# A change to a kernel

A Trainium2 kernel in Tile. Each change is traced through the code before it is run; then its result is given, and at the end why.

## The inputs

From the reference program:

~~~python
D_MODEL = 1024
BATCH = 1
SEQ = 128
DEPTH = 1
DEC_BATCH = 1
DEC_SEQ = 1024
PAST_LEN = 128
GRID_W = 64
NH_M = 4
DH_M = D_MODEL // NH_M
D_MLSTM = NH_M * DH_M
CHUNK = 64
N_Q = 8
N_KV = 2
G_Q = N_Q // N_KV
DH_A = 128
D_ATT_Q = N_Q * DH_A
D_ATT_KV = N_KV * DH_A
N_FREQ = DH_A // 4
ROPE_BASE = 10000.0
D_FF = 4 * D_MODEL
Q_BLOCK = 128
EPS = 1e-6
ALPHA = (2 * DEPTH) ** 0.25
BETA = (8 * DEPTH) ** -0.25
SPLITS = (D_MLSTM, D_MLSTM, D_MLSTM, D_MLSTM, 4 * NH_M, D_ATT_Q, D_ATT_KV, D_ATT_KV, D_MODEL, D_MODEL)
D_IN = sum(SPLITS)
kernel_name = 'hybrid_mlstm_gqa_dit_step'
_first_inputs = setup_inputs
_narrow_inputs = setup_inputs
~~~

The reference program's inputs, by name, type and shape:

~~~text
x_prompt: float32 [1, 128, 1024]
x_sample: float32 [1, 1024, 1024]
cache_k: float32 [1, 1, 128, 2, 128]
cache_v: float32 [1, 1, 128, 2, 128]
state_C: float32 [1, 1, 2, 4, 256, 256]
state_n: float32 [1, 1, 2, 4, 256]
state_m: float32 [1, 1, 2, 4]
c: float32 [1, 1024]
c_ctx: float32 [1024]
w_mod: float32 [1, 1024, 6144]
b_mod: float32 [1, 6144]
w_in: float32 [1, 1024, 7696]
b_gates: float32 [1, 16]
mlstm_norm_g: float32 [1, 1024]
q_norm_g: float32 [1, 128]
k_norm_g: float32 [1, 128]
w_bm: float32 [1, 1024, 1024]
w_ba: float32 [1, 1024, 1024]
w_out: float32 [1, 1024, 1024]
ln1_g: float32 [1, 1024]
ln1_b: float32 [1, 1024]
w_up: float32 [1, 1024, 4096]
w_down: float32 [1, 4096, 1024]
ln2_g: float32 [1, 1024]
ln2_b: float32 [1, 1024]
~~~

## The kernel

This version passes the check below. Parts that the changes do not touch are left out, as marked.

~~~python
from contextlib import ExitStack
import numpy as np
import concourse.bass as bass
import concourse.tile as tile
from concourse import mybir
from concourse._compat import with_exitstack
F32 = mybir.dt.float32
F32R = mybir.dt.float32r
AF = mybir.ActivationFunctionType
ALU = mybir.AluOpType
AX = mybir.AxisListType
D = 1024
KT = 8
NT = 9
NS = 8
TB = 384
NTB = 3
NH = 4
DH = 256
DFF = 4096
EPS = 1e-6
ALPHA = 2.0 ** 0.25
NEG = -1e30
RESERVE = 26.0
PRIME = 8
QM, KM, VM, OM, GT, QA, KA, VA, GM, GA = 0, 1024, 2048, 3072, 4096, 4112, 5136, 5392, 5648, 6672
@with_exitstack
def hybrid_step_kernel(
    ctx: ExitStack,
    tc: tile.TileContext,
    x_prompt, x_sample, cache_k, cache_v, state_C, state_n, state_m, c, c_ctx,
    w_mod, b_mod, w_in, b_gates, mlstm_norm_g, q_norm_g, k_norm_g, w_bm, w_ba, w_out,
    ln1_g, ln1_b, w_up, w_down, ln2_g, ln2_b,
    k_ident, k_sel, k_mask, k_cos, k_sin,
    y_prompt, y_sample, o_ck, o_cv, o_C, o_n, o_m,
):
    nc = tc.nc
    PSUM = bass.MemoryType.PSUM
    w_mod, w_in, w_bm, w_ba, w_out, w_up, w_down = (
        a[0] for a in (w_mod, w_in, w_bm, w_ba, w_out, w_up, w_down)
    )
    def pool(stack, name, bufs=1, **kw):
        return stack.enter_context(tc.tile_pool(name=name, bufs=bufs, reuse_waits="tile", **kw))
    def f(ap):
        return ap.bitcast(F32)
    cst = pool(ctx, "cst")
    tp = pool(ctx, "tp", 6)
    wp = pool(ctx, "wp", 4)
    rp = pool(ctx, "rp", 2)
    dr = pool(ctx, "dr", 1, space=bass.MemoryType.DRAM)
    def load(out, in_):
        nc.sync.dma_start(out=out, in_=in_)
    def store(out, in_):
        nc.sync.dma_start(out=out, in_=in_)
    def split(hi, lo, src):
        nc.scalar.activation(out=hi, in_=src, func=AF.Copy)
        nc.vector.tensor_tensor(out=lo, in0=src, in1=f(hi), op=ALU.subtract)
    def mm3(out, terms, start=True, stop=True):
        n = len(terms)
        for i, ((ah, al), (bh, bl)) in enumerate(terms):
            nc.tensor.matmul(out, lhsT=ah, rhs=bh, start=start and i == 0, stop=False)
            nc.tensor.matmul(out, lhsT=ah, rhs=bl, start=False, stop=False)
            nc.tensor.matmul(out, lhsT=al, rhs=bh, start=False, stop=stop and i == n - 1)
    def mm3g(out, terms, step, cost):
        n = len(terms)
        for i in range(0, n, step):
            mm3(out, terms[i:i + step], i == 0, i + step >= n)
            yield cost * step * 3
    def wslot(views, shape, wpool=None, tag="w"):
        raw = rp.tile([128, 1024], F32, tag="raw", name="raw")
        rv = raw[:].rearrange("p (k n) -> p k n", n=shape)
        for c0, ap in views:
            load(rv[:, :, c0:c0 + ap.shape[2]], ap)
        wpool = wpool or wp
        hi = wpool.tile([128, 1024], F32R, tag=tag + "h", name="wh")
        lo = wpool.tile([128, 1024], F32R, tag=tag + "l", name="wl")
        split(hi[:], lo[:], raw[:])
        return hi[:].rearrange("p (k n) -> p k n", n=shape), lo[:].rearrange("p (k n) -> p k n", n=shape)
    def kview(w):
        return w.rearrange("(k p) n -> p k n", p=128)
    def w_token(w, cols):
        v = kview(w)
        slots = []
        for q in range(4):
            views, c0 = [], 0
            for a, n in cols:
                views.append((c0, v[:, 2 * q:2 * q + 2, a:a + n]))
                c0 += n
            slots.append(wslot(views, 512))
        return [(slots[k // 2][0][:, k % 2, :], slots[k // 2][1][:, k % 2, :]) for k in range(KT)]
    def w_pair(w, a):
        v = kview(w)
        slots = [wslot([(0, v[:, 4 * q:4 * q + 4, a:a + 256])], 256) for q in range(2)]
        return [[(slots[k // 4][0][:, k % 4, 128 * m:128 * m + 128],
                  slots[k // 4][1][:, k % 4, 128 * m:128 * m + 128]) for k in range(KT)] for m in range(2)]
    def t_alloc():
        hi = tp.tile([128, KT, TB], F32R, tag="t", name="th")
        lo = tp.tile([128, KT, TB], F32R, tag="t", name="tl")
        return hi, lo
    def t_cols(t, k, s):
        o = (s % 3) * 128
        return t[0][:, k, o:o + 128], t[1][:, k, o:o + 128]
    ident = cst.tile([128, 128], F32, name="ident")
    sel = cst.tile([128, 2], F32, name="sel")
    mask = cst.tile([128, 2, 128], F32, name="mask")
    modT = cst.tile([128, 48, 2], F32, name="modT")
    sc1p = cst.tile([128, 8, 2], F32, name="sc1p")
    sc2p = cst.tile([128, 8, 2], F32, name="sc2p")
    bmT = cst.tile([128, 48], F32, name="bmT")
    silu = cst.tile([128, KT, 32], F32, name="silu")
    mg = cst.tile([128, 8], F32, name="mg")
    gq = cst.tile([128, 128], F32, name="gq")
    gk = cst.tile([128, 128], F32, name="gk")
    tmA = cst.tile([128, NT, 4, 4], F32, name="tmA")
    tmW = cst.tile([128, NT, 2, 4], F32, name="tmW")
    dec = cst.tile([128, 2, 4, NT], F32, name="dec")
    mhalf = cst.tile([128, 4], F32, name="mhalf")
    nc.gpsimd.memset(mhalf[:], -0.5)
    gmod = dr.tile([2, 2, 1024], F32, name="gmod")
    def mod_finish(n, ps, mmt, psx, tagx, brow, half=None):
# ... lines 121 to 124 left out
        if n // 2 in (2, 5):
            row = psx.tile([128, 512], F32, tag=tagx, name="modrow")
# ... lines 127 to 129 left out
        else:
            nb = w // 128
            b0 = a // 128
            mt = psx.tile([128, 4, 2], F32, tag=tagx, name="modt")
# ... lines 134 to 139 left out
    def xrow(s):
        return x_sample[0, 128 * s:128 * s + 128, :] if s < NS else x_prompt[0]
    st1 = ctx.enter_context(ExitStack())
    stg_ = ctx.enter_context(ExitStack())
    stf = ctx.enter_context(ExitStack())
    psg = pool(stg_, "psg", 2, space=PSUM, side="right")
    fmp = pool(stf, "fmp", 3, side="right")
    ps1 = pool(st1, "ps1", 1, space=PSUM)
    sts = st1.enter_context(ExitStack())
    stgs = [pool(sts, "stg", 2)]
    def gtile(shape=(128, 512)):
        return psg.tile(list(shape), F32, tag="g", name="g")
    def ttile(shape):
        return ps1.tile(list(shape), F32, tag="t", bufs=1, name="pt")
    def modulate(dst, s, srct, scp, sh0, tt):
        g = 0 if s < NS else 1
        for b in range(2):
            pt = tt([128, 4, 128])
            for j in range(4):
                k = 4 * b + j
                nc.tensor.transpose(pt[:, j, :], srct[:, k * 128:k * 128 + 128], ident[:])
            for j in range(4):
                k = 4 * b + j
                if b:
                    nc.scalar.activation(out=dst[:, k, :], in_=pt[:, j, :], func=AF.Identity,
                                         bias=modT[:, sh0 + k, g:g + 1], scale=scp[:, k, g:g + 1])
                else:
                    nc.vector.tensor_scalar(dst[:, k, :], pt[:, j, :], scp[:, k, g:g + 1],
                                            modT[:, sh0 + k, g:g + 1], ALU.mult, ALU.add)
    rot = [0]
    def ctile(shape):
        tag, bufs = (("kv", 2), ("t", 1), ("kv", 2))[rot[0] % 3]
        rot[0] += 1
        return ps1.tile(list(shape), F32, tag=tag, bufs=bufs, name="pc")
    kvd = [[dr.tile([128, 514], F32, name=f"kvd{h}_{s}") for s in range(NT)] for h in range(NH)]
    qd = [[dr.tile([128, 2, TB], F32, name=f"qd{h}_{b}") for b in range(NTB)] for h in range(NH)]
    hmd = [[dr.tile([128, 2, 128], F32, name=f"hmd{h}_{s}") for s in range(NT)] for h in range(NH)]
    ud = dr.tile([2, 2, 4, 1152], F32, name="ud")
    dd = dr.tile([2, 4, NT], F32, name="dd")
    qTd = [[dr.tile([128, 4, 128], F32, name=f"qTd{j}_{s}") for s in range(NT)] for j in range(2)]
    kTd = [dr.tile([128, 2, 128], F32, name=f"kTd{s}") for s in range(NT)]
    vd = [dr.tile([128, 256], F32, name=f"vd{s}") for s in range(NT)]
    gad = {nm: [[dr.tile([128, 2, TB], F32, name=f"{nm}{p}_{b}") for b in range(NTB)] for p in range(4)]
           for nm in ("om", "gm", "ga")}
    pad = [[dr.tile([128, 2, TB], F32, name=f"pa{p}_{b}") for b in range(NTB)] for p in range(4)]
    x1d = [dr.tile([128, D], F32, name=f"x1d{s}") for s in range(NT)]
    bsd = [[dr.tile([128, 2, 258], F32, name=f"bs{h}_{s}") for s in range(NS)] for h in range(NH)]
    C512, C384 = 0.2135, 0.16
    def proj_kv(h):
        w = w_token(w_in, [(KM + 256 * h, 256), (VM + 256 * h, 256)])
        yield 0
        for s in range(NT):
            g = gtile()
            yield from mm3g(g[:], [(t_cols(hT[s // 3], k, s), w[k]) for k in range(KT)], 2, C512)
            kv = stgs[-1].tile([128, 514], F32, tag="kv", name="kvs")
            nc.vector.tensor_copy(out=kv[:, 0:512], in_=g[:])
            nc.gpsimd.memset(kv[:, 512:513], 1.0)
            nc.gpsimd.memset(kv[:, 513:514], 0.0)
            store(kvd[h][s][:], kv[:])
    def proj_pair(a, dst):
        w = w_pair(w_in, a)
        yield 0
        for b in range(NTB):
            for m in range(2):
                g = gtile()
                yield from mm3g(g[:, 0:TB], [(w[m][k], (hT[b][0][:, k, :], hT[b][1][:, k, :])) for k in range(KT)], 2, C384)
                st = fmp.tile([128, TB], F32, tag="fm", name="fm")
                nc.vector.tensor_copy(out=st[:], in_=g[:, 0:TB])
                store(dst[b][:, m, :], st[:])
    def mod_late(n, half):
        a = 512 * n + 256 * half
        ps = gtile((128, 256))
        for q in range(2):
            raw = rp.tile([128, 1024], F32, tag="raw", name="raw")
            rv = raw[:].rearrange("p (k n) -> p k n", n=256)
            load(rv, wm[:, 4 * q:4 * q + 4, a:a + 256])
            for k in range(4):
                nc.tensor.matmul(ps[32 * k:32 * k + 32, :], lhsT=silu[:, 4 * q + k, :], rhs=rv[:, k, :], start=q == 0, stop=q == 1)
            yield 0.5
        brow = None
        if n // 2 in (2, 5):
            brow = stgs[-1].tile([128, 514], F32, tag="kv", name="brow")[0:2, 0:256]
            load(brow, b_mod[0, a:a + 256].partition_broadcast(2))
        mmt = stgs[-1].tile([128, 514], F32, tag="kv", name="mmt")[:, 0:256]
        nc.vector.tensor_copy(out=mmt, in_=ps[:])
        yield 0
        yield 0
        mod_finish(n, None, mmt, ps1, "t", brow, half)
    def run(gen):
        for _ in gen:
            pass
    hT = [t_alloc() for _ in range(NTB)]
    gw = ctx.enter_context(ExitStack())
    gwp = pool(gw, "gwp", 1)
    wgr = gwp.tile([128, KT, 16], F32, name="wgr")
    wgh = gwp.tile([128, KT, 4, 32], F32R, name="wgh")
    wgl = gwp.tile([128, KT, 4, 32], F32R, name="wgl")
    IG = gwp.tile([36, 1152], F32, name="IG")
    FF = gwp.tile([36, 1152], F32, name="FF")
    bg = gwp.tile([128, 1], F32, name="bg")
    m0 = gwp.tile([36, 1], F32, name="m0")
# ... lines 241 to 244 left out
    def gate_mm(g, b, ks, start, stop):
        mm3(g[:, 0:TB], [((wgh[:, k, :, :].rearrange("p g r -> p (g r)"), wgl[:, k, :, :].rearrange("p g r -> p (g r)")),
                          (hT[b][0][:, k, :], hT[b][1][:, k, :])) for k in ks], start, stop)
    with ExitStack() as s0:
        p0 = pool(s0, "p0", 1)
        cT = p0.tile([128, KT, 2], F32, name="cT")
        load(cT[:, :, 0:1], c.rearrange("b (p k) -> p k b", k=KT))
        load(cT[:, :, 1:2], c_ctx.rearrange("(p k o) -> p k o", k=KT, o=1))
        sg = p0.tile([128, KT, 2], F32, name="sg")
        nc.scalar.activation(out=sg[:], in_=cT[:], func=AF.Sigmoid)
        nc.vector.tensor_tensor(out=silu[:, :, 0:2], in0=cT[:], in1=sg[:], op=ALU.mult)
        bml = p0.tile([48, 128], F32, name="bml")
        def mod_load(n, q):
            ch = p0.tile([128, 4, 512], F32, tag="ch", bufs=4, name="ch")
            load(ch[:], wm[:, 4 * q:4 * q + 4, 512 * n:512 * n + 512])
            return ch
        def mod_mm(n, chs):
            ps = ps1.tile([128, 512], F32, tag="kv", bufs=2, name="pm")
            for q in range(2):
                for k in range(4):
                    nc.tensor.matmul(ps[32 * k:32 * k + 32, :], lhsT=silu[:, 4 * q + k, :], rhs=chs[q][:, k, :],
                                     start=q == 0, stop=q == 1)
            mmt = p0.tile([128, 4, 128], F32, tag="hf", bufs=2, name="mmt")[:].rearrange("p a b -> p (a b)")
            mod_finish(n, ps, mmt, ps1, "t", None)
# ... lines 269 to 274 left out
        for j, src in enumerate((0, 8, 4, 12)):
# ... lines 276 to 284 left out
        wz = p0.tile([128, D], F32, tag="xt", bufs=2, name="wz")[:].rearrange("p (k j r) -> p k j r", k=KT, j=4)
        nc.gpsimd.memset(wz, 0.0)
        for j, src in enumerate((0, 8, 4, 12)):
            nc.gpsimd.tensor_copy(out=wz[:, :, j, 0:4], in_=wgr[:, :, src:src + 4])
        split(wgh[:], wgl[:], wz)
        xT = p0.tile([128, 4, 1152], F32, name="xT")
        for s in range(NT):
            g = 0 if s < NS else 1
            o = (s % 3) * 128
            if s % 2:
                xt = p0.tile([128, D], F32, tag="xt", bufs=2, name="xt")
            else:
                xt = rp.tile([128, D], F32, tag="raw", name="xt")
# ... lines 298 to 302 left out
            hf = p0.tile([128, 4, 128], F32, tag="hf", bufs=2, name="hf")
# ... lines 304 to 317 left out
        go = ps1.tile([128, 2, 512], F32, tag="o", bufs=1, name="go")
        gs = ps1.tile([128, 512], F32, tag="s", bufs=1, name="gs")
# ... lines 320 to 326 left out
        for b in range(NTB):
            cuts = ((0, TB, 0),) if b < 2 else ((0, 256, 0), (256, TB, 1))
            for k in range(4, KT):
                hf = p0.tile([128, 4, 128], F32, tag="hf", bufs=2, name="hf")[:].rearrange("p a b -> p (a b)")
# ... lines 331 to 345 left out
    with ExitStack() as sg_:
        gp = pool(sg_, "gp", 1)
        T1 = gp.tile([36, 1152], F32, name="T1")
        BB = gp.tile([36, 1152], F32, name="BB")
        MM = gp.tile([36, 1152], F32, name="MM")
        MI = gp.tile([36, NT], F32, name="MI")
        K1 = gp.tile([128, 1152], F32, name="K1")
        K2 = gp.tile([64, 1152], F32, name="K2")
        UW = gp.tile([36, 2, 1152], F32, name="UW")
# ... lines 355 to 371 left out
        def cv(ap):
            return ap.rearrange("p (c t) -> p c t", t=128)
# ... lines 374 to 385 left out
        for d in range(2):
            store(o_m[0, 0, d].rearrange("(p o) -> p o", o=1), MM[32 * d:32 * d + 4, 1151:1152])
        def nat(dst, r, op):
            op(dst[r:r + 4, :], slice(0, 4), slice(0, 1152))
        def rows(src, dst, r0, op):
            op(dst[r0:r0 + 4], src[0:4, :])
            op(dst[r0 + 32:r0 + 36, 0:1024][:, ::-1], src[32:36, 0:1024])
            op(dst[r0 + 32:r0 + 36, 1024:1152][:, ::-1], src[32:36, 1024:1152])
        def ex(scale):
            return lambda o, i: nc.scalar.activation(out=o, in_=i, func=AF.Exp, scale=scale)
        nc.vector.tensor_tensor(out=cv(T1[:]), in0=cv(BB[:]), in1=MI[:].unsqueeze(2).to_broadcast([36, NT, 128]), op=ALU.add)
        rows(T1, UW[:, 1, :], 0, ex(1.0))
        decs = gp.tile([36, NT], F32, name="decs")
# ... lines 399 to 426 left out
    def mt(shape, tag, bufs=1, dt_=F32):
        return mp.tile(list(shape), dt_, tag=tag, bufs=bufs, name=tag)
    def load_kv(h, s):
        kv = mt([128, 514], "kvt", 2)
        load(kv[:], kvd[h][s][:])
        vh, vl = mt([128, 258], "vh", 2, F32R), mt([128, 258], "vl", 2, F32R)
        split(vh[:], vl[:], kv[:, 256:514])
        return kv, (vh, vl)
    def kv_update(kv, v, h, s, d):
        wk = mt([128, 256], "wk")
        nc.vector.tensor_scalar(wk[:], kv[:, 0:256], tmW[:, s, d, h:h + 1], None, ALU.mult)
        wh, wl = mt([128, 256], "wkh", 2, F32R), mt([128, 256], "wkl", 2, F32R)
        split(wh[:], wl[:], wk[:])
        out = []
        for m in range(2):
            ps = ps1.tile([128, 512], F32, tag="kv", bufs=2, name="kvp")
            sl = slice(128 * m, 128 * m + 128)
            mm3(ps[:, 0:258], [((wh[:, sl], wl[:, sl]), (v[0][:], v[1][:]))])
            out.append(ps)
        return out
    def load_state(dst, h, d):
        load(dst[:, :, 0:256], state_C[0, 0, d, h].rearrange("(k p) e -> p k e", p=128))
        load(dst[:, :, 256:257], state_n[0, 0, d, h].rearrange("(k p o) -> p k o", p=128, o=1))
        nc.gpsimd.memset(dst[:, :, 257:258], 0.0)
    def mlstm(h):
        cur = mt([128, 2, 258], "st", 3)
# ... lines 453 to 466 left out
        qts = {}
        def first(s):
            if s % 3 == 0:
                qt = mt([128, 2, TB], "qt", 2)
# ... lines 471 to 486 left out
        def finish_h(s, hs):
            pt = ttile([128, 2, 128])
            for m in range(2):
                nc.tensor.transpose(pt[:, m, :], hs[:, 128 * m:128 * m + 128], ident[:])
            ho = mt([128, 2, 128], "ho", 2)
            for m in range(2):
                nc.scalar.activation(out=ho[:, m, :], in_=pt[:, m, :], func=AF.Copy, scale=mg[:, 2 * h + m:2 * h + m + 1])
            store(hmd[h][s][:], ho[:])
# ... lines 495 to 497 left out
        for s in range(NT):
# ... lines 499 to 502 left out
            sp = ps1.tile([128, 512], F32, tag="s", bufs=1, name="sp")
# ... lines 504 to 528 left out
            op = ps1.tile([128, 2, 512], F32, tag="o", bufs=1, name="op")
# ... lines 530 to 569 left out
        yield 1
    def qk_prep(ps, nh, gain, s, dst, cache_out=None):
        n = nh * 128
        xq = mt([128, 4, 128], "xq", 4)
# ... lines 574 to 585 left out
        if s < NS:
# ... lines 587 to 597 left out
            nc.vector.tensor_tensor(out=xq, in0=xq, in1=tt, op=ALU.add)
        def fin():
            pt = ttile([128, 4, 128])
            for i in range(nh):
                nc.tensor.transpose(pt[:, i, :], xq[:, i, :], ident[:])
            qs = mt([128, 4, 128], "qs")
            nc.scalar.activation(out=qs[:, 0:nh, :], in_=pt[:, 0:nh, :], func=AF.Copy)
            store(dst, qs[:, 0:nh, :])
        return fin
    def tok_prep(cols, each):
        w = w_token(w_in, [(cols, 512)])
        yield 0
        fin = []
# ... lines 611 to 619 left out
    def proj_q(j):
        yield from tok_prep(QA + 512 * j, lambda g, s: qk_prep(g, 4, gq, s, qTd[j][s][:]))
    def kva(g, s):
        va = mt([128, 256], "va", 1)
        nc.scalar.activation(out=va[:], in_=g[:, 256:512], func=AF.Copy)
        store(vd[s][:], va[:])
        if s == NS:
            store(o_cv[0, 0].rearrange("t h d -> t (h d)"), va[:])
        return qk_prep(g, 2, gk, s, kTd[s][:], o_ck[0, 0] if s == NS else None)
    FT, FP = 9 * 24 * C512, 6 * 24 * C384
# ... lines 630 to 633 left out
        jobs = []
# ... lines 635 to 637 left out
        for nm, a in (("om", OM), ("gm", GM), ("ga", GA)):
# ... lines 639 to 665 left out
    left = [6 * FT + 15 * FP - RESERVE]
    def pull(t):
        while t > 0:
            x = next(fill, None)
            if x is None:
                return
            t -= x
            left[0] -= x
# ... lines 674 to 677 left out
        for _ in mlstm(h):
# ... lines 679 to 685 left out
    def at(shape, tag, bufs=1, dt_=F32):
        return ap_.tile(list(shape), dt_, tag=tag, bufs=bufs, name=tag)
    def t2(shape):
        return psg.tile(list(shape), F32, tag="g", name="t2")
    KH = at([128, 2, 1152], "kh", 1, F32R)
    KL = at([128, 2, 1152], "kl", 1, F32R)
    VH = at([128, NT, 256], "vh", 1, F32R)
    VL = at([128, NT, 256], "vl", 1, F32R)
    def prologue():
# ... lines 695 to 723 left out
        pkv.extend([wp.tile([128, 1024], F32R, tag="wh", name="pkh"), wp.tile([128, 1024], F32R, tag="wl", name="pkl")])
        split(pkv[0][:, 0:512], pkv[1][:, 0:512], pf[:, 0:512])
    pkv = []
    def gsplit(hi, lo, src):
        nc.gpsimd.tensor_copy(out=hi, in_=src)
        nc.gpsimd.tensor_tensor(out=lo, in0=src, in1=f(hi), op=ALU.subtract)
    def haT_out(hq, c0, pv):
        done_, n = 0, pv.shape[1]
        while done_ < n:
            b, o = divmod(c0 + done_, TB)
            w = min(n - done_, TB - o)
            split(haT[b][0][:, hq, o:o + w], haT[b][1][:, hq, o:o + w], pv[:, done_:done_ + w])
            done_ += w
    def load_q(hq, s0, n):
        q = at([128, 2, 128], "qf", 2)
        for i in range(n):
            load(q[:, i, :], qTd[hq // 4][s0 + i][:, hq % 4, :])
        return q
    qblk, pblk, pexp = {}, {}, {}
    units = [(b, hq, i) for b in range(4) for hq in range(8) for i in range(2)]
    def att_s(u):
# ... lines 745 to 751 left out
        sa = ps2.tile([128, 2, 512], F32, tag="sa", bufs=2, name="sa")
        sb = ps2.tile([128, 512], F32, tag="sb", bufs=1, name="sb")
# ... lines 754 to 757 left out
        nm = at([128, 2], "nm", 3)
# ... lines 759 to 770 left out
    def att_t(u, g):
        b, hq, i = units[u]
        if i == 0:
            pblk[u // 2, g] = (at([128, 3, 256], "ph", 6, F32R), at([128, 3, 256], "pl", 6, F32R))
        hi, lo = pblk[u // 2, g]
        pt = t2([128, 3, 128])
        for k in range(3):
            kt = 3 * g + k
            nc.tensor.transpose(pt[:, k, :], pexp[u][:, kt * 128:kt * 128 + 128], ident[:])
        split(hi[:, :, i * 128:i * 128 + 128], lo[:, :, i * 128:i * 128 + 128], pt[:])
    def att_v(n):
        b, hq, _ = units[2 * n]
        j = hq // 4
        pv = ps2.tile([128, 512], F32, tag="v", bufs=1, name="pv")
        for kt in range(NT):
            hi, lo = pblk[n, kt // 3]
            sl = slice(128 * j, 128 * j + 128)
            mm3(pv[:, 0:256], [((VH[:, kt, sl], VL[:, kt, sl]), (hi[:, kt % 3, :], lo[:, kt % 3, :]))], kt == 0, kt == NT - 1)
            yield
        haT_out(hq, 256 * b, pv[:, 0:256])
        yield
    def att_prompt(j):
        raw = rp.tile([128, 1024], F32, tag="raw", name="pq")
        qf, pe = raw[:, 0:512], raw[:, 512:1024]
        load(qf, qTd[j][NS][:].rearrange("p h t -> p (h t)"))
        qh = wp.tile([128, 1024], F32R, tag="wh", name="pqh")[:, 0:512]
        ql = wp.tile([128, 1024], F32R, tag="wl", name="pql")[:, 0:512]
# ... lines 798 to 803 left out
        nm = at([128, 4], "pnm", 2)
# ... lines 805 to 816 left out
        hi, lo = pkv[0][:, 512:1024], pkv[1][:, 512:1024]
# ... lines 818 to 820 left out
        v0 = 256 + 128 * j
        mm3(pv[:].rearrange("p h t -> p (h t)"), [((pkv[0][:, v0:v0 + 128], pkv[1][:, v0:v0 + 128]), (hi, lo))])
        split(haT[2][0][:, 4 * j:4 * j + 4, 256:TB], haT[2][1][:, 4 * j:4 * j + 4, 256:TB], pv[:])
        yield
    def prompt_all():
        for j in range(2):
            yield from att_prompt(j)
    def step(gen, n):
        for _ in range(n):
            if gen is not None:
                next(gen, None)
    for t in prologue():
        pull(t)
# ... lines 834 to 836 left out
    run(fill)
    stf.close()
    haT.extend(t_alloc() for _ in range(NTB))
    pr = prompt_all()
    NU = len(units)
    gv = None
    for u in range(NU):
        last = u % 2
        step(gv, last)
        att_t(u, 0)
        if u + 2 < NU:
            att_s(u + 2)
        step(gv, 1 + last)
        att_t(u, 1)
        step(gv, 1)
        att_t(u, 2)
        step(gv, 10 if last else 3)
        step(pr, 1)
        if last:
            gv = att_v(u // 2)
    step(gv, 20)
    step(pr, 40)
    stg_.close()
    st2.close()
    st3r = ctx.enter_context(ExitStack())
    st3 = ctx.enter_context(ExitStack())
    ps3t = pool(st3r, "ps3t", 2, space=PSUM, side="right")
    dp = pool(st3r, "dp", 1, side="right")
    ps3 = pool(st3, "ps3", 4, space=PSUM)
    xw = pool(st3, "xw", 4)
    t2x = pool(st3, "t2x", 2)
    def dt_(shape, tag, bufs=1, ty=F32):
        return dp.tile(list(shape), ty, tag=tag, bufs=bufs, name=tag)
    def g3t(shape=(128, 512)):
        return ps3.tile(list(shape), F32, tag="g", name="g3")
    def t3(shape):
        return ps3t.tile(list(shape), F32, tag="t", name="t3")
    def resident(w, feature, qs=range(8)):
        v = kview(w)
        out = []
        for q in qs:
            wpl = wp if q < 4 else xw
            if feature:
                p, half = q // 2, q % 2
                out.append(wslot([(0, v[:, 4 * half:4 * half + 4, 256 * p:256 * p + 256])], 256, wpl))
            else:
                half, kq = q // 4, q % 4
                out.append(wslot([(0, v[:, 2 * kq:2 * kq + 2, 512 * half:512 * half + 512])], 512, wpl))
        return out
    def feat(ws, m, k):
        hi, lo = ws[2 * (m // 2) + k // 4]
        c0 = 128 * (m % 2)
        return hi[:, k % 4, c0:c0 + 128], lo[:, k % 4, c0:c0 + 128]
    def make_hmo(b, t, hs=range(NH)):
        for h in hs:
            om = dt_([128, 2, TB], "m", 8)
            hm = dt_([128, 2, TB], "m", 8)
            load(om[:], gad["om"][h][b][:])
            for i in range(3):
                load(hm[:, :, 128 * i:128 * i + 128], hmd[h][3 * b + i][:])
            nc.scalar.activation(out=om[:], in_=om[:], func=AF.Sigmoid)
            nc.vector.tensor_tensor(out=om[:], in0=om[:], in1=hm[:], op=ALU.mult)
            split(t[0][:, 2 * h:2 * h + 2, :], t[1][:, 2 * h:2 * h + 2, :], om[:])
    def x_alloc():
        return (t2x.tile([128, KT, TB], F32R, tag="x", name="xh"), t2x.tile([128, KT, TB], F32R, tag="x", name="xl"))
    wba = resident(w_ba, True)
    wbm = []
    hmo = [x_alloc()]
    for p in range(4):
        for b in range(NTB):
            ga = dt_([128, 2, TB], "m", 8)
            load(ga[:], gad["ga"][p][b][:])
            nc.scalar.activation(out=ga[:], in_=ga[:], func=AF.Sigmoid)
            for m in range(2):
                g = g3t()
                mm3(g[:, 0:TB], [(feat(wba, 2 * p + m, k), (haT[b][0][:, k, :], haT[b][1][:, k, :])) for k in range(KT)])
                nc.vector.tensor_tensor(out=ga[:, m, :], in0=g[:, 0:TB], in1=ga[:, m, :], op=ALU.mult)
            store(pad[p][b][:], ga[:])
        wbm += resident(w_bm, True, (2 * p, 2 * p + 1))
        make_hmo(0, hmo[0], (p,))
    hmo += [t_alloc(), t_alloc()]
    mrg = [t_alloc(), x_alloc(), t_alloc()]
    for b in range(NTB):
        mg_ = mrg[b]
        for p in range(4):
            gm = dt_([128, 2, TB], "m", 8)
            load(gm[:], gad["gm"][p][b][:])
            nc.scalar.activation(out=gm[:], in_=gm[:], func=AF.Sigmoid)
            pa = dt_([128, 2, TB], "m", 8)
            load(pa[:], pad[p][b][:])
            for m in range(2):
                g = g3t()
                mm3(g[:, 0:TB], [(feat(wbm, 2 * p + m, k), (hmo[b][0][:, k, :], hmo[b][1][:, k, :])) for k in range(KT)])
                nc.vector.tensor_tensor(out=gm[:, m, :], in0=g[:, 0:TB], in1=gm[:, m, :], op=ALU.mult)
                nc.vector.tensor_tensor(out=gm[:, m, :], in0=gm[:, m, :], in1=pa[:, m, :], op=ALU.add)
                split(mg_[0][:, 2 * p + m, :], mg_[1][:, 2 * p + m, :], gm[:, m, :])
            if b + 1 < NTB:
                make_hmo(b + 1, hmo[b + 1], (p,))
    def ln_stats(st, mk):
        mv = mk([128, 2], "bmv", 2)
        nc.vector.bn_aggr(out=mv[:], in_=st[:].rearrange("p a b -> p (a b)"))
        rs = mk([128, 1], "brs", 2)
        nc.gpsimd.tensor_scalar(rs[:], mv[:, 1:2], EPS, None, ALU.add)
        nc.gpsimd.tensor_tensor(out=rs[:], in0=rs[:], in1=mhalf[:, 0:1], op=ALU.pow)
        return mv, rs
    def layer_norm(y, mk, gain, bias):
        st = mk([128, 2, 6], "bst", 2)
        for i in range(2):
            nc.vector.bn_stats(out=st[:, i, :], in_=y[:, 512 * i:512 * i + 512])
        mv, rs = ln_stats(st, mk)
        nc.vector.tensor_scalar(y, y, mv[:, 0:1], rs[:], ALU.subtract, ALU.mult)
        nc.gpsimd.tensor_tensor(out=y, in0=y, in1=gain, op=ALU.mult)
        nc.vector.tensor_tensor(out=y, in0=y, in1=bias, op=ALU.add)
    x1s = []
    def modulate2(s):
        if s % 3 == 0:
            h2T.append(t_alloc())
        hf = dt_([128, KT, 128], "m", 8)
        modulate(hf, s, x1s[s], sc2p, 24, t3)
        o = (s % 3) * 128
        split(h2T[s // 3][0][:, :, o:o + 128], h2T[s // 3][1][:, :, o:o + 128], hf[:])
    wo = resident(w_out, False)
    l1g = dt_([128, D], "m", 8)
    l1b = dt_([128, D], "m", 8)
    g1t = dt_([128, D], "m", 8)
    load(l1g[:], ln1_g[0].partition_broadcast(128))
    load(l1b[:], ln1_b[0].partition_broadcast(128))
    h2T = []
    for s in range(NT):
        if s in (0, NS):
            load(g1t[:], gmod[0, 0 if s < NS else 1, :].partition_broadcast(128))
        xt = dt_([128, D], "m", 8)
        load(xt[:], xrow(s))
        for half in range(2):
            g = g3t()
            terms = []
            for k in range(KT):
                hi, lo = wo[4 * half + k // 2]
                terms.append((t_cols(mrg[s // 3], k, s), (hi[:, k % 2, :], lo[:, k % 2, :])))
            mm3(g[:], terms)
            cs = slice(512 * half, 512 * half + 512)
            yt = dt_([128, 512], "m", 8)
            nc.vector.tensor_tensor(out=yt[:], in0=g[:], in1=g1t[:, cs], op=ALU.mult)
            nc.vector.scalar_tensor_tensor(out=xt[:, cs], in0=xt[:, cs], scalar=ALPHA, in1=yt[:], op0=ALU.mult, op1=ALU.add)
        layer_norm(xt[:], dt_, l1g[:], l1b[:])
        store(x1d[s][:], xt[:])
        x1s.append(xt)
        if s:
            modulate2(s - 1)
    st3.close()
    st4 = ctx.enter_context(ExitStack())
    ps4 = pool(st4, "ps4", 3, space=PSUM)
    fp = pool(st4, "fp", 1)
    def ft(shape, tag, bufs=1, ty=F32):
        return fp.tile(list(shape), ty, tag=tag, bufs=bufs, name=tag)
    NFB = DFF // 256
    wdv = kview(w_down)
    def up(fb, mid=None, each=None):
        w = w_pair(w_up, 256 * fb)
        ah = ft([128, 2, 1152], "ah", 2, F32R)
        al = ft([128, 2, 1152], "al", 2, F32R)
        for b in range(NTB):
            for m in range(2):
                if (b, m) == (1, 1) and mid:
                    mid()
                g = ps4.tile([128, 512], F32, tag="u", name="u4")
                mm3(g[:, 0:TB], [(w[m][k], (h2T[b][0][:, k, :], h2T[b][1][:, k, :])) for k in range(KT)])
                r = ft([128, 512], "r", 2)[:, 0:TB]
                nc.scalar.activation(out=r, in_=g[:, 0:TB], func=AF.Relu)
                nc.vector.tensor_tensor(out=r, in0=r, in1=r, op=ALU.mult)
                sl = slice(b * TB, b * TB + TB)
                split(ah[:, m, sl], al[:, m, sl], r)
                if each:
                    each()
        return ah, al
    def down(fbs, parts, last):
        ws = [(a, m, wslot([(0, wdv[:, 2 * fb + m:2 * fb + m + 1, :])], 1024)) for fb, a in zip(fbs, parts) for m in range(2)]
        for s in range(NT):
            ts_ = slice(128 * s, 128 * s + 128)
            if last:
                st = ft([128, 2, 6], "bst", 2)
            for half in range(2):
                cs = slice(512 * half, 512 * half + 512)
                g = ps4.tile([128, 512], F32, tag="d", name="d4")
                mm3(g[:], [((a[0][:, m, ts_], a[1][:, m, ts_]), (w[0][:, 0, cs], w[1][:, 0, cs])) for a, m, w in ws])
                if fbs[0] == 0:
                    nc.vector.tensor_copy(out=acc[:, s, cs], in_=g[:])
                elif not last:
                    nc.vector.tensor_tensor(out=acc[:, s, cs], in0=acc[:, s, cs], in1=g[:], op=ALU.add)
                else:
                    tm = ft([128, 512], "r", 2)
                    nc.vector.tensor_tensor(out=tm[:], in0=g[:], in1=g2t[0 if s < NS else 1][:, cs], op=ALU.mult)
                    nc.vector.tensor_tensor(out=acc[:, s, cs], in0=acc[:, s, cs], in1=tm[:], op=ALU.add)
                    nc.vector.bn_stats(out=st[:, half, :], in_=acc[:, s, cs])
            if last:
                if s:
                    finish(s - 1, *fin)
                fin = ln_stats(st, ft)
        if last:
            finish(NT - 1, *fin)
    g2t = []
    def residual(s):
        if not g2t:
            for g in range(2):
                t = ft([128, D], f"g2{g}")
                load(t[:], gmod[1, g, :].partition_broadcast(128))
                g2t.append(t)
        x1 = ft([128, D], "x1")
        load(x1[:], x1d[s][:])
        y = acc[:, s, :]
        nc.vector.tensor_tensor(out=y, in0=y, in1=g2t[0 if s < NS else 1][:], op=ALU.mult)
        nc.vector.scalar_tensor_tensor(out=y, in0=x1[:], scalar=ALPHA, in1=y, op0=ALU.mult, op1=ALU.add)
    def finish(s, mv, rs):
        out = y_sample[0, 128 * s:128 * s + 128, :] if s < NS else y_prompt[0]
        nmu = ft([128, 1], "nmu", 2)
        nc.vector.tensor_scalar(nmu[:], mv[:, 0:1], -1.0, None, ALU.mult)
        n = 1 if s < NS else 2
        for i in range(n):
            w = D // n
            cs = slice(w * i, w * i + w)
            y = acc[:, s, cs]
            nc.scalar.activation(out=y, in_=y, func=AF.Identity, bias=nmu[:])
            nc.vector.scalar_tensor_tensor(out=y, in0=y, scalar=rs[:], in1=l2g[:, cs], op0=ALU.mult, op1=ALU.mult)
            (nc.gpsimd if s < NS else nc.vector).tensor_tensor(out=y, in0=y, in1=l2b[:, cs], op=ALU.add)
            store(out[:, cs], y)
    a = up(0, lambda: modulate2(NS))
    st3r.close()
    st4r = ctx.enter_context(ExitStack())
    accp = pool(st4r, "accp", 1, side="right")
    acc = accp.tile([128, NT, D], F32, name="acc")
    for fb in range(NFB - 2):
        nxt = up(fb + 1)
        down([fb], [a], False)
        a = nxt
    todo = list(range(NT))
    def some():
        for _ in range(2):
            if todo:
                residual(todo.pop(0))
    b = up(NFB - 1, None, some)
    while todo:
        some()
    l2 = tp.tile([128, 2, D], F32, tag="t", name="l2")
    l2g, l2b = l2[:, 0, :], l2[:, 1, :]
    load(l2g, ln2_g[0].partition_broadcast(128))
    load(l2b, ln2_b[0].partition_broadcast(128))
    down([NFB - 2, NFB - 1], [a, b], True)
_INS = ['x_prompt', 'x_sample', 'cache_k', 'cache_v', 'state_C', 'state_n', 'state_m', 'c', 'c_ctx',
        'w_mod', 'b_mod', 'w_in', 'b_gates', 'mlstm_norm_g', 'q_norm_g', 'k_norm_g', 'w_bm', 'w_ba', 'w_out',
        'ln1_g', 'ln1_b', 'w_up', 'w_down', 'ln2_g', 'ln2_b']
_OUTS = [((1, 128, 1024), 'float32'), ((1, 1024, 1024), 'float32'), ((1, 1, 128, 2, 128), 'float32'),
         ((1, 1, 128, 2, 128), 'float32'), ((1, 1, 2, 4, 256, 256), 'float32'), ((1, 1, 2, 4, 256), 'float32'),
# ... lines 1089 to 1107 left out
def kernel(**inputs):
# ... lines 1109 to 1111 left out
    from concourse.bass_utils import run_bass_kernel_spmd as _run
    nc = _bacc.Bacc("TRN2", target_bir_lowering=False, num_devices=1)
    arrays, args = {}, []
    for name, a in [(k, inputs[k]) for k in _INS] + _constants():
        a = np.ascontiguousarray(a)
        arrays[f"in_{name}_dram"] = a
        args.append(nc.dram_tensor(f"in_{name}_dram", a.shape, _mybir.dt.from_np(a.dtype), kind="ExternalInput").ap())
    for i, (shape, dtype) in enumerate(_OUTS):
        dt = _mybir.dt.from_np(np.dtype(dtype))
        args.append(nc.dram_tensor(f"out_{i}_dram", shape, dt, kind="ExternalOutput").ap())
    with _tile.TileContext(nc) as tc:
        hybrid_step_kernel(tc, *args)
    r = _run(nc, [arrays], core_ids=[0])
    return tuple(r.results[0][f"out_{i}_dram"] for i in range(len(_OUTS)))
~~~

## The check

Each version is built for the chip and then run in the instruction-level simulator with its race detector on. The run must end, and the outputs must be finite and agree with the reference within bounds. A version can fail by a data race, a semaphore race, a deadlock, NaN or inf, wrong values, a read of memory that it has not written, or a refusal by the build. The simulator fills memory that was never written with NaN and refuses most reads of bytes that still belong to an earlier tile. Tile gives a tile its slot at its first write; tiles of one tag take their slots in the order in which the code first writes them, while other ready work may be reordered; a deadlock over slots is found when the kernel is built.

## Change 1, to the kernel above

~~~diff
--- before.py
+++ after.py
@@ -23,6 +23,8 @@
 NEG = -1e30
 RESERVE = 26.0
 PRIME = 8
+NFB = DFF // 256
+SUB = ((0, 256), (512, 320))
 QM, KM, VM, OM, GT, QA, KA, VA, GM, GA = 0, 1024, 2048, 3072, 4096, 4112, 5136, 5392, 5648, 6672
 @with_exitstack
 def hybrid_step_kernel(
@@ -44,9 +46,10 @@
     def f(ap):
         return ap.bitcast(F32)
     cst = pool(ctx, "cst")
-    tp = pool(ctx, "tp", 6)
-    wp = pool(ctx, "wp", 4)
-    rp = pool(ctx, "rp", 2)
+    stw = ctx.enter_context(ExitStack())
+    tp = pool(stw, "tp", 6)
+    wp = pool(stw, "wp", 4)
+    rp = pool(stw, "rp", 2)
     dr = pool(ctx, "dr", 1, space=bass.MemoryType.DRAM)
     def load(out, in_):
         nc.sync.dma_start(out=out, in_=in_)
@@ -183,6 +186,8 @@
            for nm in ("om", "gm", "ga")}
     pad = [[dr.tile([128, 2, TB], F32, name=f"pa{p}_{b}") for b in range(NTB)] for p in range(4)]
     x1d = [dr.tile([128, D], F32, name=f"x1d{s}") for s in range(NT)]
+    h2d = [dr.tile([128, KT, 128], F32, name=f"h2d{s}") for s in range(NT)]
+    ffd = [[dr.tile([128, 2, 2 * n], F32, name=f"ff{fb}_{i}") for i, (_, n) in enumerate(SUB)] for fb in range(NFB)]
     bsd = [[dr.tile([128, 2, 258], F32, name=f"bs{h}_{s}") for s in range(NS)] for h in range(NH)]
     C512, C384 = 0.2135, 0.16
     def proj_kv(h):
@@ -859,7 +864,7 @@
     stg_.close()
     st2.close()
     st3r = ctx.enter_context(ExitStack())
-    st3 = ctx.enter_context(ExitStack())
+    st3 = stw.enter_context(ExitStack())
     ps3t = pool(st3r, "ps3t", 2, space=PSUM, side="right")
     dp = pool(st3r, "dp", 1, side="right")
     ps3 = pool(st3, "ps3", 4, space=PSUM)
@@ -949,19 +954,15 @@
         nc.vector.tensor_tensor(out=y, in0=y, in1=bias, op=ALU.add)
     x1s = []
     def modulate2(s):
-        if s % 3 == 0:
-            h2T.append(t_alloc())
         hf = dt_([128, KT, 128], "m", 8)
         modulate(hf, s, x1s[s], sc2p, 24, t3)
-        o = (s % 3) * 128
-        split(h2T[s // 3][0][:, :, o:o + 128], h2T[s // 3][1][:, :, o:o + 128], hf[:])
+        store(h2d[s][:], hf[:])
     wo = resident(w_out, False)
     l1g = dt_([128, D], "m", 8)
     l1b = dt_([128, D], "m", 8)
     g1t = dt_([128, D], "m", 8)
     load(l1g[:], ln1_g[0].partition_broadcast(128))
     load(l1b[:], ln1_b[0].partition_broadcast(128))
-    h2T = []
     for s in range(NT):
         if s in (0, NS):
             load(g1t[:], gmod[0, 0 if s < NS else 1, :].partition_broadcast(128))
@@ -984,71 +985,227 @@
         if s:
             modulate2(s - 1)
     st3.close()
+    stw.close()
     st4 = ctx.enter_context(ExitStack())
-    ps4 = pool(st4, "ps4", 3, space=PSUM)
+    ps4 = pool(st4, "ps4", 1, space=PSUM)
     fp = pool(st4, "fp", 1)
     def ft(shape, tag, bufs=1, ty=F32):
         return fp.tile(list(shape), ty, tag=tag, bufs=bufs, name=tag)
-    NFB = DFF // 256
+    ORDER = ("a11", "s2", "a12", "s3", "s1", "a22", "s4")
+    acts = {}
+    def act_load(i):
+        o, n = SUB[i]
+        out = []
+        for kh in range(2):
+            for th in range(2):
+                t = ft([128, 4, 320], f"b{kh}{th}")[:, :, 0:n]
+                c = o + th * n
+                while c < o + th * n + n:
+                    w = min(128 - c % 128, o + th * n + n - c)
+                    load(t[:, :, c - o - th * n:c - o - th * n + w], h2d[c // 128][:, 4 * kh:4 * kh + 4, c % 128:c % 128 + w])
+                    c += w
+                out.append(t)
+        return out
+    def act_forms(i, pieces):
+        n = SUB[i][1]
+        b11, b12, b21, b22 = pieces
+        def form(nm, src):
+            hi = ft([128, 4, n], f"f{nm}{i}h", 1, F32R)
+            lo = ft([128, 4, n], f"f{nm}{i}l", 1, F32R)
+            split(hi[:], lo[:], src)
+            acts[nm, i] = (hi, lo)
+        def sub(out, x, y):
+            nc.vector.tensor_tensor(out=out, in0=x, in1=y, op=ALU.subtract)
+        form("a11", b11)
+        t1 = ft([128, 4, 320], "bt")[:, :, 0:n]
+        sub(t1, b12, b11)
+        sub(b11, b22, t1)
+        form("s2", b11)
+        yield
+        form("a12", b21)
+        yield
+        sub(b12, b22, b12)
+        form("s3", b12)
+        yield
+        form("s1", t1)
+        yield
+        sub(b11, b21, b11)
+        form("a22", b11)
+        yield
+        form("s4", b22)
+        yield
+    wuv = kview(w_up)
+    def up_load(fb):
+        out = []
+        for kh in range(2):
+            t = ft([128, 4, 256], "ur", 3)
+            load(t[:], wuv[:, 4 * kh:4 * kh + 4, 256 * fb:256 * fb + 256])
+            out.append(t)
+        return out
+    def up_forms(raw):
+        a11, a21 = raw[0][:, :, 0:128], raw[0][:, :, 128:256]
+        a12, a22 = raw[1][:, :, 0:128], raw[1][:, :, 128:256]
+        def comb(tag, x, y, op):
+            t = ft([128, 4, 128], tag)
+            nc.gpsimd.tensor_tensor(out=t[:], in0=x, in1=y, op=op)
+            return t[:]
+        def form(src):
+            hi, lo = ft([128, 4, 128], "uh", 3, F32R), ft([128, 4, 128], "ul", 3, F32R)
+            split(hi[:], lo[:], src)
+            return hi, lo
+        s1 = comb("s1", a21, a22, ALU.add)
+        s2 = comb("s2", s1, a11, ALU.subtract)
+        yield form(a11)
+        s3 = comb("s3", a11, a21, ALU.subtract)
+        yield form(s2)
+        s4 = comb("s4", a12, s2, ALU.subtract)
+        yield form(a12)
+        yield form(s3)
+        yield form(s1)
+        yield form(a22)
+        yield form(s4)
+    def pt4(tag, i):
+        return ps4.tile([128, SUB[i][1]], F32, tag=f"{tag}{i}", bufs=1, name=tag)
+    def tsum(out, x, y):
+        nc.vector.tensor_tensor(out=out, in0=x, in1=y, op=ALU.add)
+    def evac(st, j, fb, i):
+        n = SUB[i][1]
+        X, Y, Z = st["x"], st.get("y"), st.get("z")
+        def u(tag):
+            st[tag] = ft([128, n], f"{tag}_{i}", 1)
+            return st[tag][:]
+        if j == 0:
+            nc.scalar.activation(out=u("u1"), in_=X[:], func=AF.Copy)
+            st["a"] = ft([128, 2, 640], "ao", 2)[:, :, 0:2 * n]
+        elif j == 1:
+            tsum(u("u2"), st["u1"][:], Y[:])
+        elif j == 2:
+            c11 = st["a"][:, 0, 0:n]
+            nc.scalar.activation(out=c11, in_=X[:], func=AF.Relu)
+            nc.scalar.activation(out=c11, in_=c11, func=AF.Square)
+        elif j == 3:
+            tsum(u("u3"), st["u1"][:], Y[:])
+        else:
+            dst = st["a"][:, 1, n:2 * n] if j == 4 else st["a"][:, 1, 0:n] if j == 5 else st["a"][:, 0, n:2 * n]
+            x, y = ((st["u3"], Z), (st["u1"], Y), (st["u2"], Z))[j - 4]
+            tsum(dst, x[:], y[:])
+            if j == 4:
+                return
+            if j == 5:
+                dst = st["a"][:, 1, :]
+            nc.vector.scalar_tensor_tensor(out=dst, in0=dst, scalar=0.0, in1=dst, op0=ALU.max, op1=ALU.mult)
+            if j == 6:
+                store(ffd[fb][i][:], st["a"])
+    BANK = ("x", "y", "x", "y", "z", "y", "z")
+    def up_run(jobs):
+        nxt = up_load(jobs[0][0])
+        for n, (fb, subs, hook) in enumerate(jobs):
+            gen = up_forms(nxt)
+            w = [next(gen) for _ in range(3)]
+            if n + 1 < len(jobs):
+                nxt = up_load(jobs[n + 1][0])
+            sts = {i: {} for i in subs}
+            for j, nm in enumerate(ORDER):
+                for i in subs:
+                    st = sts[i]
+                    if nm in ("a11", "s2", "s1"):
+                        st[BANK[j]] = pt4(BANK[j], i)
+                        fresh = True
+                    else:
+                        fresh = False
+                    if hook:
+                        hook(j)
+                    bh, bl = acts[nm, i]
+                    wh, wl = w[j]
+                    o = st[BANK[j]][:]
+                    first = fresh
+                    for k in range(4):
+                        for a_, b_ in ((wh, bh), (wh, bl), (wl, bh)):
+                            nc.tensor.matmul(o, lhsT=a_[:, k, :], rhs=b_[:, k, :], start=first,
+                                             stop=k == 3 and b_ is bh and a_ is wl, skip_group_check=True)
+                            first = False
+                    evac(st, j, fb, i)
+                x = next(gen, None)
+                if x is not None:
+                    w.append(x)
+    p0_ = act_load(0)
+    g0 = act_forms(0, p0_)
+    next(g0)
+    next(g0)
+    def hook0(j):
+        next(g0, None)
+        if j == 2:
+            modulate2(NS)
+    g1 = []
+    def hook1(j):
+        if not g1:
+            g1.append(act_forms(1, act_load(1)))
+        next(g1[0], None)
+    up_run([(0, (0,), hook0), (1, (0,), None), (0, (1,), hook1), (1, (1,), None)] + [(fb, (0, 1), None) for fb in range(2, NFB)])
+    st4.close()
+    st3r.close()
+    st5 = ctx.enter_context(ExitStack())
+    ps5 = pool(st5, "ps5", 4, space=PSUM)
+    ep = pool(st5, "ep", 1)
+    def et(shape, tag, bufs=1, ty=F32):
+        return ep.tile(list(shape), ty, tag=tag, bufs=bufs, name=tag)
     wdv = kview(w_down)
-    def up(fb, mid=None, each=None):
-        w = w_pair(w_up, 256 * fb)
-        ah = ft([128, 2, 1152], "ah", 2, F32R)
-        al = ft([128, 2, 1152], "al", 2, F32R)
-        for b in range(NTB):
-            for m in range(2):
-                if (b, m) == (1, 1) and mid:
-                    mid()
-                g = ps4.tile([128, 512], F32, tag="u", name="u4")
-                mm3(g[:, 0:TB], [(w[m][k], (h2T[b][0][:, k, :], h2T[b][1][:, k, :])) for k in range(KT)])
-                r = ft([128, 512], "r", 2)[:, 0:TB]
-                nc.scalar.activation(out=r, in_=g[:, 0:TB], func=AF.Relu)
-                nc.vector.tensor_tensor(out=r, in0=r, in1=r, op=ALU.mult)
-                sl = slice(b * TB, b * TB + TB)
-                split(ah[:, m, sl], al[:, m, sl], r)
-                if each:
-                    each()
-        return ah, al
-    def down(fbs, parts, last):
-        ws = [(a, m, wslot([(0, wdv[:, 2 * fb + m:2 * fb + m + 1, :])], 1024)) for fb, a in zip(fbs, parts) for m in range(2)]
+    acc = et([128, NT, D], "acc")
+    def down_load(fb):
+        ws = []
+        ar = et([128, 2, 1152], "ar", 2)
+        o = 0
+        for i, (_, n) in enumerate(SUB):
+            load(ar[:, :, o:o + 2 * n], ffd[fb][i][:])
+            o += 2 * n
+        for m in range(2):
+            raw = et([128, D], "dw", 2)
+            load(raw[:], wdv[:, 2 * fb + m, :])
+            ah, al = et([128, 1152], "ah", 5, F32R), et([128, 1152], "al", 5, F32R)
+            split(ah[:], al[:], ar[:, m, :])
+            wh, wl = et([128, D], "wh", 5, F32R), et([128, D], "wl", 5, F32R)
+            split(wh[:], wl[:], raw[:])
+            ws.append((ah, al, wh, wl))
+        return ws
+    def down(ws, first, last):
         for s in range(NT):
             ts_ = slice(128 * s, 128 * s + 128)
             if last:
-                st = ft([128, 2, 6], "bst", 2)
+                st = et([128, 2, 6], "bst", 2)
             for half in range(2):
                 cs = slice(512 * half, 512 * half + 512)
-                g = ps4.tile([128, 512], F32, tag="d", name="d4")
-                mm3(g[:], [((a[0][:, m, ts_], a[1][:, m, ts_]), (w[0][:, 0, cs], w[1][:, 0, cs])) for a, m, w in ws])
-                if fbs[0] == 0:
+                g = ps5.tile([128, 512], F32, tag="d", name="d4")
+                mm3(g[:], [((ah[:, ts_], al[:, ts_]), (wh[:, cs], wl[:, cs])) for ah, al, wh, wl in ws])
+                if first:
                     nc.vector.tensor_copy(out=acc[:, s, cs], in_=g[:])
                 elif not last:
                     nc.vector.tensor_tensor(out=acc[:, s, cs], in0=acc[:, s, cs], in1=g[:], op=ALU.add)
                 else:
-                    tm = ft([128, 512], "r", 2)
+                    tm = et([128, 512], "r", 2)
                     nc.vector.tensor_tensor(out=tm[:], in0=g[:], in1=g2t[0 if s < NS else 1][:, cs], op=ALU.mult)
                     nc.vector.tensor_tensor(out=acc[:, s, cs], in0=acc[:, s, cs], in1=tm[:], op=ALU.add)
                     nc.vector.bn_stats(out=st[:, half, :], in_=acc[:, s, cs])
             if last:
                 if s:
                     finish(s - 1, *fin)
-                fin = ln_stats(st, ft)
+                fin = ln_stats(st, et)
         if last:
             finish(NT - 1, *fin)
     g2t = []
     def residual(s):
         if not g2t:
             for g in range(2):
-                t = ft([128, D], f"g2{g}")
+                t = et([128, D], f"g2{g}")
                 load(t[:], gmod[1, g, :].partition_broadcast(128))
                 g2t.append(t)
-        x1 = ft([128, D], "x1")
+        x1 = et([128, D], "x1")
         load(x1[:], x1d[s][:])
         y = acc[:, s, :]
         nc.vector.tensor_tensor(out=y, in0=y, in1=g2t[0 if s < NS else 1][:], op=ALU.mult)
         nc.vector.scalar_tensor_tensor(out=y, in0=x1[:], scalar=ALPHA, in1=y, op0=ALU.mult, op1=ALU.add)
     def finish(s, mv, rs):
         out = y_sample[0, 128 * s:128 * s + 128, :] if s < NS else y_prompt[0]
-        nmu = ft([128, 1], "nmu", 2)
+        nmu = et([128, 1], "nmu", 2)
         nc.vector.tensor_scalar(nmu[:], mv[:, 0:1], -1.0, None, ALU.mult)
         n = 1 if s < NS else 2
         for i in range(n):
@@ -1059,28 +1216,16 @@
             nc.vector.scalar_tensor_tensor(out=y, in0=y, scalar=rs[:], in1=l2g[:, cs], op0=ALU.mult, op1=ALU.mult)
             (nc.gpsimd if s < NS else nc.vector).tensor_tensor(out=y, in0=y, in1=l2b[:, cs], op=ALU.add)
             store(out[:, cs], y)
-    a = up(0, lambda: modulate2(NS))
-    st3r.close()
-    st4r = ctx.enter_context(ExitStack())
-    accp = pool(st4r, "accp", 1, side="right")
-    acc = accp.tile([128, NT, D], F32, name="acc")
+    nxt = down_load(0)
     for fb in range(NFB - 2):
-        nxt = up(fb + 1)
-        down([fb], [a], False)
-        a = nxt
-    todo = list(range(NT))
-    def some():
-        for _ in range(2):
-            if todo:
-                residual(todo.pop(0))
-    b = up(NFB - 1, None, some)
-    while todo:
-        some()
-    l2 = tp.tile([128, 2, D], F32, tag="t", name="l2")
-    l2g, l2b = l2[:, 0, :], l2[:, 1, :]
-    load(l2g, ln2_g[0].partition_broadcast(128))
-    load(l2b, ln2_b[0].partition_broadcast(128))
-    down([NFB - 2, NFB - 1], [a, b], True)
+        cur, nxt = nxt, down_load(fb + 1)
+        down(cur, fb == 0, False)
+    l2g, l2b = et([128, D], "l2g"), et([128, D], "l2b")
+    load(l2g[:], ln2_g[0].partition_broadcast(128))
+    load(l2b[:], ln2_b[0].partition_broadcast(128))
+    for s in range(NT):
+        residual(s)
+    down(nxt + down_load(NFB - 1), False, True)
 _INS = ['x_prompt', 'x_sample', 'cache_k', 'cache_v', 'state_C', 'state_n', 'state_m', 'c', 'c_ctx',
         'w_mod', 'b_mod', 'w_in', 'b_gates', 'mlstm_norm_g', 'q_norm_g', 'k_norm_g', 'w_bm', 'w_ba', 'w_out',
         'ln1_g', 'ln1_b', 'w_up', 'w_down', 'ln2_g', 'ln2_b']
~~~

### Trace

1. The diff in order.
   - Constants: `NFB` moves up and `SUB = ((0, 256), (512, 320))` is new.
   - `tp`, `wp`, `rp` move from `ctx` to `stw`.
   - New DRAM tiles `h2d[s]` [128,8,128] and `ffd[fb][i]` [128,2,2n].
   - `st3` is entered on `stw`. `modulate2` stores `hf` to `h2d` instead of splitting into `h2T`. `stw.close()` follows `st3.close()`.
   - `ps4` becomes bufs 1 with tags x, y, z for each of two parts. `fp` gains tags b.., bt, f.., ur, s1-s4, uh, ul, u1-u3 and ao.
   - `act_load`, `act_forms`, `up_load`, `up_forms`, `evac` and `up_run` form the up projection from seven products.
   - `st4` and then `st3r` close. `ps5` (4 banks) and `ep` open for the down projection, with `acc`, `ar`, `dw`, `ah`, `al`, `wh`, `wl`.
   - The tail (residual, finish, gains) moves to `ep`.

2. Is the algebra right? With `t1` = B12-B11, `b11` becomes T2 = B22-t1, `b12` becomes T3 = B22-B12, and later `b11` becomes B21-T2. Weights give S1 = A21+A22, S2 = S1-A11, S3 = A11-A21, S4 = A12-S2.
   - Bank x: M1 is copied to `u1` at j=0, then x = M1 + A12·B21 = C11 at j=2.
   - Bank y: S2·T2 gives `u2` = M1+M6. S3·T3 is added, so `u3` = M1+M6+M7. Then A22·(B21-T2) is added, and `u1`+y = C21.
   - Bank z: S1·T1 gives `u3`+z = C22. S4·B22 is added, and `u2`+z = C12.
   
   Destinations: C11 in row 0 columns 0:n, C12 in row 0 n:2n, C21 in row 1 0:n, C22 in row 1 n:2n. These match weight half m and token half. max(x,0)*x is the squared relu. At j=5 it covers all of row 1, which j=4 and j=5 have filled. Algebra agrees.

3. Do accumulation flags survive the partial reads? `first = fresh` is true only for a11, s2 and s1. The Trainium skill's page "PSUM — Partial Sum Buffer" states that a matmul without `first_mm` adds where the bit is set, and that a synchronised read in mid-group is allowed. Each of the six tags has its own bank, so no other group's first matmul clears its bits. The copy of x at j=0 and the adds on y are ordered against the later matmuls by the tile dependencies. No fault here.

4. Are activation forms ready before use? Two `next(g0)` calls make a11, s2, a12. In job 0 `hook0` adds s3 before j=0, s1 before j=1, a22 before j=2 and s4 before j=3. In job 2 `hook1` at j=0 makes a11 and s2, at j=1 a12, at j=2 s3, at j=5 s4. Each is written before its turn.

5. Does `h2d[8]` exist when read? `act_load(0)` covers tokens 0..511, thus `h2d[0..3]`. `modulate2(NS)` stores `h2d[8]` in job 0 at j=2, and `act_load(1)` runs in job 2. Its ranges are 512..831 and 832..1151. At c=768, w=64; at c=832 the source is columns 64:128 of `h2d[6]`. The pieces cover 320 columns each and end at 1152. The DRAM dependency orders store and load.

6. Can the rotating weights deadlock? `uh` and `ul` have 3 slots. Three forms are made, then s3 after j=0 has read a11, s1 after j=1, a22 after j=2 and s4 after j=3. `ur` has 3 slots and two tiles a job. The fourth tile takes the slot of `raw[0]`, whose last reads (form a11, s2 comb, s3 comb) are already emitted by the third `next(gen)`. No cycle appears. `ao` with 2 slots waits only on an earlier store.

7. PSUM: `ps3t` holds 2 banks and `ps4` six tags of one bank, together 8. The parts are 1024 and 1280 bytes and each fits a bank. After both close, `ps5` uses 4.

8. Is the closing order of `stw` legal? `st3` is closed first, then rp, wp, tp. Whether `gwp` was closed earlier lies in left-out lines, so nothing is drawn from it.

9. Does `fp` fit? Per partition in bytes:
   - b00..b11: 4 x 4·320·4 = 20480; bt 5120.
   - forms: 7 names x hi and lo x (4096 + 5120) = 129024.
   - ur 3 x 4096 = 12288; s1..s4 4 x 2048 = 8192; uh and ul 6 x 2048 = 12288.
   - u1..u3: 3 x (1024 + 1280) = 6912; ao 2 x 5120 = 10240.
   
   The sum is 204544.

10. What is open beside it? `dp` is in `st3r`, which closes only after `st4.close()`. Its tag m is 8 x 4096 = 32768, with bst, bmv and brs about 256 more: 33024. The printed `cst` tiles add 512+32+1024+384+64+64+192+1024+32+512+512+576+288+288+32 = 5536. The total is 204544+33024+5536 = 243104.

11. Which limit applies? The Trainium skill's page "SBUF — State Buffer" gives 224 KiB active on trn2 and about 208 KiB = 212992 usable after the descriptor scratch. 243104 exceeds both 212992 and 229376. Test the method against the old code: cst 5536 + tp 73728 + wp 32768 + rp 8192 + xw 32768 + t2x 24576 + dp 33024 = 210592, which is below 212992 and agrees with a version that builds.

12. Could lifetimes rescue it? Without `dp` the sum would be 210080 and would fit. But `dp` is genuinely needed in job 0: `modulate2(NS)` takes `hf` from it and reads `x1s[8]`. It stays open through every later `up_run` job, while all 14 `f..0` tags persist to the last job and the `f..1` tags are added in job 2. Freed `tp`, `wp`, `rp` space is already excluded from the sum.

13. The last stage: acc 36864, ar 18432, dw 8192, ah/al 46080, wh/wl 40960, r 4096, g2 8192, x1 4096, gains 8192, small tiles besides. That is near 176 KB plus `cst`, and fits. Five slots of ah cover the four used by the final `down`. The columns of `ar` are 0:512 then 512:1152, in token order.

14. Forecast: arithmetic, order and banks hold on the printed lines, but the up stage asks about 30 KB per partition more than exists with `dp` still open. That would be met at the build, before any run, so refusal for lack of space ranks first.

Verdict before the run: the build refuses it (chance of passing: 6 in 100).

### Result

The version was refused by the build.

~~~text
ValueError: Not enough space for pool "fp" with 199.75 kb per partition, max_allocated=0 in MemoryType.SB. There was 170.1875 kb per partition left
  Pool allocated at kernel.py:45
  line 1268, in kernel: hybrid_step_kernel(tc, *args)
~~~

## Trying a fix

Steps 9 to 12 found this: the 204544 bytes of step 9 are the message's 199.75 kb for "fp", against 170.1875 kb left while `dp` is open. Only `modulate2(NS)` needs `dp`, so moving that call ahead lets `st3r` close before `fp` opens.

~~~diff
--- before.py
+++ after.py
@@ -985,6 +985,8 @@
         if s:
             modulate2(s - 1)
+    modulate2(NS)
     st3.close()
     stw.close()
+    st3r.close()
     st4 = ctx.enter_context(ExitStack())
     ps4 = pool(st4, "ps4", 1, space=PSUM)
@@ -1135,6 +1137,4 @@
     def hook0(j):
         next(g0, None)
-        if j == 2:
-            modulate2(NS)
     g1 = []
     def hook1(j):
@@ -1144,5 +1144,4 @@
     up_run([(0, (0,), hook0), (1, (0,), None), (0, (1,), hook1), (1, (1,), None)] + [(fb, (0, 1), None) for fb in range(2, NFB)])
     st4.close()
-    st3r.close()
     st5 = ctx.enter_context(ExitStack())
     ps5 = pool(st5, "ps5", 4, space=PSUM)
~~~

Closing `dp` returns 33024 bytes, 32.25 kb, so about 202.44 kb stand against 199.75 kb: a margin near 2.7 kb. `h2d[8]` is stored before every `act_load`, and `ps3t` no longer sits beside the six banks of `ps4`. The `m` tiles keep their order of first writes. What remains is a fault that the early refusal hid, in the partial reads of PSUM or the reuse of slots; the traced order gives none. Chance of passing: 80 in 100.

The patched version passed the check.

The run confirms that the patched version builds, ends and agrees with the reference; it was not run on a chip. The patch cures the fault, since `dp` and `fp` are no longer open together. It keeps the seven products. The margin near 2.7 kb was reckoned, not printed by the run.

## Why change 1 failed

The rule that decides is that a pool must fit beside every pool still open. It comes from the message, and the roughly 208 KiB usable in the Trainium skill's page "SBUF — State Buffer" agrees with it. Before the change, `fp` was small enough to share the time of `dp` for the late `modulate2(NS)`, and the large `acc` was opened in `accp` only after `st3r.close()`.

On a chip. The build refuses this version, so no program exists and nothing reaches a chip.

The trace in hindsight. The forecast was right. Steps 9 to 12 decided it and hold. Step 10's total overruns the usable space by 30112 bytes, close to the real shortfall of 30272. Step 8 left the closing of `gwp` open as unprinted; the patched version builds with `stw.close()` in place, so the stack order is accepted. The algebra, accumulation, weight rotation and last stage of steps 2 to 6 and 13 were not run in the refused version; the patched version keeps them, except that the `h2d[8]` store of step 5 now comes before job 0, and passes. Of step 7, the six banks of `ps4` stay, while `ps3t` is now closed before they open.

To carry over. When a change opens a pool or enlarges one, add up its tags per partition beside every pool whose stack is still open at that line, especially one kept alive for a single late call.
